# A change to a kernel

A Trainium2 kernel in raw Bass. Each change is traced through the code before it is run; then its result is given, and at the end why.

## The inputs

From the reference program:

~~~python
D_MODEL = 1024
BATCH = 1
SEQ = 1024
DEPTH = 2
HEAD_DIM = 64
GRID_W = 64
RMS_EPS = 1e-6
NEG = -1e30
A_HEADS = 8
B_HEADS = 8
DILATED_BRANCHES = ((128, 1), (512, 4), (2048, 16))
WIN_BLOCK = 128
NA_ROWS = 8
NA_COLS = 16
C_HEADS = 16
Q_LORA = 384
KV_LORA = 128
QK_NOPE = 64
QK_ROPE = 32
V_DIM = 64
ROPE_THETA = 10000.0
Q_BLOCK = 128
T5_BUCKETS = 32
T5_MAX_DIST = 1024
T5_HEADS = max(A_HEADS, C_HEADS)
D_FF = -(-8 * D_MODEL // (3 * 256)) * 256
N_EVEN = (DEPTH + 1) // 2
N_ODD = DEPTH // 2
kernel_name = "hybrid_dilated_natten_mla_encoder"
_drawn_inputs = setup_inputs
def setup_inputs(seed: int = 0) -> dict:
    key = jax.random.key(seed)
    ks = jax.random.split(key, 20)
    f32 = jnp.float32
    def w(k, shape, fan_in):
        return jax.random.normal(k, shape, f32) * (fan_in ** -0.5)
    def gain(k, shape):
        return 1.0 + 0.01 * jax.random.normal(k, shape, f32)
    mix_a_b = (A_HEADS + B_HEADS) * HEAD_DIM
    return {
        "x": jax.random.normal(ks[0], (BATCH, SEQ, D_MODEL), f32),
        "t5_table": 0.1 * jax.random.normal(ks[1], (T5_BUCKETS, T5_HEADS), f32),
        "attn_norm": gain(ks[2], (DEPTH, D_MODEL)),
        "ffn_norm": gain(ks[3], (DEPTH, D_MODEL)),
        "even_w_in": w(ks[4], (N_EVEN, D_MODEL, 3 * mix_a_b), D_MODEL),
        "na_rpb": 0.1 * jax.random.normal(ks[5], (N_EVEN, B_HEADS, 2 * NA_ROWS - 1, 2 * NA_COLS - 1), f32),
        "even_w_out": w(ks[6], (N_EVEN, mix_a_b, D_MODEL), mix_a_b),
        "odd_w_in": w(ks[7], (N_ODD, D_MODEL, Q_LORA + KV_LORA + QK_ROPE), D_MODEL),
        "mla_q_norm": gain(ks[8], (N_ODD, Q_LORA)),
        "mla_w_uq": w(ks[9], (N_ODD, Q_LORA, C_HEADS * (QK_NOPE + QK_ROPE)), Q_LORA),
        "mla_kv_norm": gain(ks[10], (N_ODD, KV_LORA)),
        "mla_w_uk": w(ks[11], (N_ODD, KV_LORA, C_HEADS * QK_NOPE), KV_LORA),
        "mla_w_uv": w(ks[12], (N_ODD, KV_LORA, C_HEADS * V_DIM), KV_LORA),
        "odd_w_out": w(ks[13], (N_ODD, C_HEADS * V_DIM, D_MODEL), C_HEADS * V_DIM),
        "ffn_w_gate": w(ks[14], (DEPTH, D_MODEL, D_FF), D_MODEL),
        "ffn_w_up": w(ks[15], (DEPTH, D_MODEL, D_FF), D_MODEL),
        "ffn_w_down": w(ks[16], (DEPTH, D_FF, D_MODEL), D_FF),
        "final_norm": gain(ks[17], (D_MODEL,)),
    }
def setup_inputs(seed=0):
    import zlib
    import numpy as np
    out = dict(_drawn_inputs(seed))
    spreads = {}
    factors = {'t5_table': 4.676,
     'attn_norm': 8.0,
     'ffn_norm': 5.646,
     'na_rpb': 4.706,
     'mla_q_norm': 8.0,
     'mla_kv_norm': 8.0,
     'final_norm': 5.748}
    for name, (base, spread) in spreads.items():
        noise = np.random.default_rng([zlib.crc32(name.encode()), seed]).standard_normal(out[name].shape)
        drawn = base * np.exp(spread * noise) if base else spread * noise
        out[name] = __import__('jax').numpy.asarray(drawn.astype(out[name].dtype))
    for name, factor in factors.items():
        out[name] = (out[name] * factor).astype(out[name].dtype)
    return out
~~~

## The kernel

This version passes the check below. Parts that the changes do not touch are left out, as marked.

~~~python
from contextlib import ExitStack
import concourse.bass as bass
from concourse import mybir
F32 = mybir.dt.float32
F32R = mybir.dt.float32r
ALU = mybir.AluOpType
ACT = mybir.ActivationFunctionType
P = 128
SEQ = 1024
DM = 1024
KT = DM // P
HALF = SEQ // 2
QB = SEQ // P
HD = 64
# ... lines 15 to 18 left out
QT, KVT, ROPE = 3, 1, 32
UQ = HD + ROPE
C_SCALE = float(UQ) ** -0.5
# ... lines 22 to 28 left out
NSTEP = 2 * QB
PAIRS = 8
TILES = PAIRS * NSTEP
# ... lines 32 to 60 left out
PHASES = [
# ... lines 62 to 70 left out
    ("attn_c", {"st0": 8 * PAIRS, "whi": 2 * PAIRS, "ws": 2 * PAIRS, "sw": QT * PAIRS}),
# ... lines 72 to 86 left out
def at(phase, sem, n, it=0, per=0):
    unit = 16 if sem in DMAS else 1
    v = (BASE[phase].get(sem, 0) + n) * unit
    return v if per == 0 else it * (per * unit) + v
def filler_even(t):
    pair, x = (t - 5) // NSTEP + 1, (t - 5) % NSTEP
# ... lines 93 to 104 stand in the diff
    return ap.rearrange("p (b c) -> p b c", c=P)
def build(nc, x, t5, gains, w_even, rpb, w_even_out, w_odd, w_uq, w_uk, w_uv, w_odd_out, w_gate, w_up,
          w_down, eye, flip, onehot, cos, sin, mask_b, out):
    ctx = ExitStack()
    with ctx:
        def sb(name, shape, dt):
            return ctx.enter_context(nc.sbuf_tensor(name, shape, dt))
        xT = sb("xT", [P, KT * SEQ], F32)
        stage = sb("stage", [P, 2, KT * P], F32)
        row = sb("row", [P, SEQ], F32)
        rstd = sb("rstd", [P, SEQ], F32)
        hT = sb("hT", [P, 2, KT, SEQ], F32R)
        W = sb("W", [P, 2, 2, KT * P], F32R)
        kq = sb("kq", [P, 9, SEQ], F32R)
        vv = sb("vv", [P, QB, 2, P], F32R)
        pt = sb("pt", [P, 6 * SEQ], F32R)
        eye_t = sb("eye_t", [P, P], F32)
        flip_t = sb("flip_t", [P, P], F32)
        ones = sb("ones", [P, P], F32)
        gain = sb("gain", [P, 44], F32)
        eps = sb("eps", [P, 1], F32)
# ... lines 126 to 131 stand in the diff
        PT = pt[:, :].rearrange("p (s k u q) -> p s k u q", s=2, k=QB, u=3)
        act = pt[:, 0:4 * SEQ].rearrange("p (f s t) -> p f s t", f=2, s=2)
        cos_t = stage[:, 1, :]
# ... lines 135 to 142 left out
        park = nc.dram_tensor("park", (P, KT * SEQ), F32, kind="Internal").ap()
        heads = nc.dram_tensor("heads", (DM, SEQ), F32, kind="Internal").ap()
        rel_a = nc.dram_tensor("rel_a", (8, REL), F32, kind="Internal").ap()
        rel_c = nc.dram_tensor("rel_c", (16, REL), F32, kind="Internal").ap()
# ... lines 147 to 153 stand in the diff
        xin = [stage[:, 0, :], stage[:, 1, :], row[:, :], rstd[:, :]]
        def plain(eng):
            eng.sem_inc(S["passed"], 1)
# ... lines 157 to 160 left out
        def even_ops(h):
            return [kq[:, 3 * (h % 3) + j, :] for j in range(3)]
        def latent_ops(h):
            if h % 3 == 0:
# ... lines 165 to 170 stand in the diff
            return a_window(t % QB)
        def even_bank(pair, n):
            return (psS[n // 2][:, n % 2 * HALF:(n % 2 + 1) * HALF] if n < 4 else psD[7 - n]) if pair == 0 else ps_p
        def c_bank(pair, n):
            if pair > 0:
                return ps_p
            return (psS[0][:, 0:HALF], psS[0][:, HALF:SEQ], psS[1][:, 0:HALF], psS[1][:, HALF:SEQ],
                    psT[0], psT[1], psD[3], psD[2])[n]
        block = ctx.enter_context(nc.Block())
        @block.sync
        def _(sp):
# ... lines 182 to 212 left out
            def rel_table(rel, t0, h, head):
                if h >= 2:
                    sp.wait_ge(S["biased"], t0 + QB * (h - 1))
# ... lines 216 to 225 left out
            def store_head(t0, g):
                pair, e, c = g // 8, g // 4 % 2, g % 4 * 256
                sp.wait_ge(S["o_sum"], t0 // 2 + g + 1)
                sp.dma_start(heads[pair * P + e * HD:pair * P + (e + 1) * HD, c:c + 256], o_out[:, g % 2, :])\
                    .then_inc(S[f"od{g % 2}"], 16)
            def early_heads(ph, t0, tiles):
                for b in range(2):
                    sp.wait_ge(S[f"od{b}"], 16 * (t0 // 4 + 4 * (tiles[-1] + 1)))
# ... lines 234 to 239 stand in the diff
            sp.wait_ge(S["pk"], at("load", "pk", 1))
            sp.wait_ge(S["nl"], at("norm_a0", "nl", 16))
# ... lines 242 to 253 stand in the diff
                        even_weights(n)
                if step == 9 and pair < 3:
                    rel_table(rel_a, 0, 2 * pair + 2, 2 * pair + 2)
# ... lines 257 to 262 left out
                if t == (PAIRS - 1) * NSTEP + 6:
                    sp.wait_ge(S["prod"], 6 * PAIRS)
                    early_heads("proj_0", 0, EARLY["proj_0"])
            def proj_weights(ph, w):
                sp.wait_ge(S["ws"], at(ph, "ws", 0))
                if ph == "proj_1":
                    sp.wait_ge(S["r_rot"], 6 * PAIRS)
# ... lines 270 to 289 left out
            load("latent", 4, w_odd[:, 4 * P:4 * P + ROPE].rearrange("(k p) c -> p k c", p=P))
# ... lines 291 to 295 left out
            uq = w_uq.rearrange("(k p) (h c) -> k p h c", p=P, c=UQ)
            def latent_weights(pair):
                sp.wait_ge(S["ws"], at("attn_c", "ws", 2 * pair))
                for k in range(QT):
                    sp.dma_start(stage[:, 0, k * P:(k + 1) * P].rearrange("p (h c) -> p h c", h=2),
                                 uq[k, :, 2 * pair:2 * pair + 2, 0:HD]).then_inc(S["st0"], 16)
                    o = (QT + k) * P
                    sp.dma_start(stage[:, 0, o:o + 2 * ROPE].rearrange("p (h c) -> p h c", h=2),
                                 uq[k, :, 2 * pair:2 * pair + 2, HD:UQ]).then_inc(S["st0"], 16)
                o = 2 * QT * P
# ... lines 306 to 320 stand in the diff
                    rel_table(rel_c, TILES, 2 * pair + 2, 2 * pair + 2)
                if step == 1 and 1 <= pair < PAIRS:
                    rel_table(rel_c, TILES, 2 * pair + 1, 2 * pair + 1)
                if t == (PAIRS - 1) * NSTEP + 6:
                    sp.wait_ge(S["prod"], 14 * PAIRS)
                    sp.wait_ge(S["scored"], TILES + 15 * QB)
# ... lines 327 to 329 left out
            for t in range(QB):
# ... lines 331 to 335 left out
        def _(pool):
# ... lines 337 to 342 left out
            def split(ph, n, w, free, it=0, per=0, cols=KT * P, dmas=1, buf=None, swap=None):
# ... lines 344 to 353 left out
                src, hi, lo = stage[:, b, 0:cols], wslot(w, 0)[:, 0:cols], wslot(w, 1)[:, 0:cols]
                plain(pool)
                pool.tensor_copy(hi, src).then_inc(S["whi"], 1)
                pool.wait_ge(S["whi"], at(ph, "whi", n + 1, it, per))
                pool.tensor_tensor(lo, src, hi.bitcast(F32), ALU.subtract).then_inc(S["ws"], 1)
# ... lines 359 to 364 left out
            def even_split(n, half):
                if half == 0:
                    pool.wait_ge(S[f"st{n % 2}"], at("even", f"st{n % 2}", n // 2 + 1))
                    if n >= 2:
                        pool.wait_ge(S["prod"], 2 * (n - 1))
                half_split("even", n, half, n % 2, n % 2, None)
            def latent_split(pair, half):
                if half == 0:
# ... lines 373 to 377 left out
                    if pair >= 2:
                        pool.wait_ge(S["prod"], 6 * PAIRS + 8 * (pair - 1))
                half_split("attn_c", pair, half, pair % 2, 0, None)
            def normalise(t0, t, window):
                s = score(t)[:, 0:window(t)[1]]
                pool.wait_ge(S["recip"], t0 + t + 1)
                pool.tensor_scalar(s, s, rden[:, t % 4:t % 4 + 1], 1.0, ALU.mult, ALU.mult).then_inc(S["normed"], 1)
            def split_heads(ph, n):
                j = BACK[ph][0][n]
                pool.wait_ge(S["ol0"], at(ph, "ol0", len(EARLY[ph])))
                hi, lo = hT[:, 0, j, :], hT[:, 1, j, :]
                pool.tensor_copy(hi, lo.bitcast(F32)).then_inc(S["eh"], 1)
                pool.wait_ge(S["eh"], at(ph, "eh", n + 1))
                pool.tensor_tensor(lo, lo.bitcast(F32), hi.bitcast(F32), ALU.subtract).then_inc(S["el"], 1)
# ... lines 392 to 426 left out
            for n in range(5):
                split("latent", n, n % 3, ("sc", n - 2, 0) if n >= 3 else None,
                      cols=KT * P if n < 4 else KT * ROPE)
# ... lines 430 to 445 left out
        def _(pe):
            def product(ps, h, ks, wop, rhs, norm=None):
                o = ps[:, h * HALF:(h + 1) * HALF]
                for n, k in enumerate(ks):
                    if norm in BACK:
                        if k in BACK[norm][1]:
                            pe.wait_ge(S["nl"], at(norm, "nl", BACK[norm][1].index(k) + 1))
# ... lines 453 to 499 left out
            def scores(t0, t, window, operands):
                k0, nk, _ = window(t)
# ... lines 502 to 510 left out
                mm.then_inc(S["scored"], 1)
# ... lines 512 to 522 left out
            def values(t0, g, window):
                k0, nk, _ = window(2 * g)
# ... lines 525 to 532 left out
                for j in range(nk // P):
                    for s in range(2):
                        mm = pe.matmul(blocks(ps_o[:, 0:256]), vv[:, k0 // P + j, g // 4 % 2, :],
# ... lines 536 to 538 left out
            def turn_v(t0, pair, h):
                n = t0 // 8 + 2 * pair + h
                pe.wait_ge(S["v_row"], n + 1)
                if h:
                    pe.wait_ge(S["v_lo"], n)
                elif pair:
                    pe.wait_ge(S["v_row"], n + 2)
                for j in range(4):
                    o = h * HALF + j * P
                    mm = pe.transpose(ps_p[:, j * P:(j + 1) * P], row[:, o:o + P], eye_t[:, :])
                mm.then_inc(S["v_turn"], 1)
            def even_product(pair, n, part):
                c, h = n // 2, n % 2
                if part == 0:
                    pe.wait_ge(S["ws"], at("even", "ws", 2 * (3 * pair + c) + 2))
# ... lines 554 to 563 stand in the diff
                for k in range(4 * part, 4 * part + 4):
                    if pair == 0 and c == 0:
                        pe.wait_ge(S["nl"], at("norm_a0", "nl", KT * h + k + 1))
# ... lines 567 to 569 left out
                if part:
                    mm.then_inc(S["prod"], 1)
            def even_operands(h):
                q, kh, kl = even_ops(h)
                return [(q, kh), (q, kl)]
            for n in range(6):
                even_product(0, n, 0)
                even_product(0, n, 1)
            for t in range(-1, TILES + 3):
                pair, step = t // NSTEP, t % NSTEP
# ... lines 580 to 589 stand in the diff
                if t >= 4 and t % 2 == 0:
                    values(0, (t - 4) // 2, window_even)
                if step in (2, 3) and 0 <= pair < PAIRS:
                    turn_v(0, pair, step - 2)
                if filler_even(t):
                    even_product(*filler_even(t))
# ... lines 596 to 606 left out
            def ffn(ph, norm):
                with pe.Fori(0, NFF, 1) as it:
                    for f in range(2):
                        for h, g in FFN_ORDER:
# ... lines 611 to 613 left out
                            sem = "pr" if g else "sl"
                            pe.wait_ge(S[sem], at(ph, sem, 2 * f + h - 1, it, 4))
# ... lines 616 to 648 left out
            for c in range(2, 5):
                pe.wait_ge(S["ws"], at("latent", "ws", c + 1))
                pe.wait_ge(S["raw"], at("latent", "raw", c - 1))
                for h in range(2):
                    mm = product(psS[c % 2], h, range(KT),
                                 lambda s, k, c=c: whalf(c % 3, s, k, P if c < 4 else ROPE), h_of)
                mm.then_inc(S["sc"], 1)
            mean_square("latent", [QT, KVT])
            def c_product(pair, n):
                kind, h = n // 2, n % 2
                if n == (0 if pair else 2):
                    pe.wait_ge(S["ws"], at("attn_c", "ws", 2 * pair + 2))
# ... lines 661 to 674 stand in the diff
                elif kind == 1:
                    pe.wait_ge(S["nl"], at("latent", "nl", 2 * QT))
                ks, off = ((3,), 2 * QT * P) if kind == 0 else ((3,), 2 * QT * P + P) if kind == 3 else \
                    (range(QT), QT * P if kind == 1 else 0)
                o = c_bank(pair, n)
                for i, k in enumerate(ks):
                    j = 0 if kind in (0, 3) else k
                    hi, lo = whalf(pair % 2, 0, j, off=off), whalf(pair % 2, 1, j, off=off)
                    pe.matmul(o, hi, h_of(0, k, h), start=i == 0, stop=False)
                    pe.matmul(o, hi, h_of(1, k, h), start=False, stop=False)
                    mm = pe.matmul(o, lo, h_of(0, k, h), start=False, stop=i == len(ks) - 1)
                mm.then_inc(S["prod"], 1)
            def c_operands(h):
                qh, ql, kh, kl = [x[0:UQ, :] for x in latent_ops(h)]
                return [(qh, kh), (qh, kl), (ql, kh)]
            for n in (2, 3, 0, 1, 4, 5, 6, 7):
                c_product(0, n)
            for t in range(-1, TILES + 3):
                pair, step = t // NSTEP, t % NSTEP
# ... lines 694 to 705 stand in the diff
                if t >= 4 and t % 2 == 0:
                    values(TILES, (t - 4) // 2, window_c)
                if step in (2, 3) and 0 <= pair < PAIRS:
                    turn_v(TILES, pair, step - 2)
                if filler_c(t):
                    c_product(*filler_c(t))
# ... lines 712 to 717 left out
            for t in range(QB):
# ... lines 719 to 727 left out
        def _(sc):
# ... lines 729 to 732 left out
            def root(ph, n, u, h, width):
                sc.wait_ge(S["sqm"], at(ph, "sqm", u))
                sc.activation(rstd[:, h * HALF:(h + 1) * HALF], psD[h][:, :], ACT.Sqrt,
                              bias=eps[:, 0:1], scale=1.0 / width).then_inc(S["sr"], 1)
# ... lines 737 to 740 left out
            def norm(ph, keep=True, park_x=False):
                if ph in AHEAD:
                    for j in range(KT):
# ... lines 744 to 746 left out
                        to = rstd[:, 0:HALF] if j == 0 else row[:, (j % 2) * HALF:(j % 2 + 1) * HALF]
                        sc.activation(to, x3[:, j, 0:HALF], ACT.Square).then_inc(S["sq"], 1)
# ... lines 749 to 772 left out
            def keep_p_hi(t0, t, window):
                nt = window(t)[1] // P
                cut = (nt + 1) // 2
                if t >= 3:
                    sc.wait_ge(S["pv"], t0 // 2 + (t - 3) // 2 + 1)
                for b, (j0, j1) in enumerate(((0, cut), (cut, nt))):
                    sc.wait_ge(S["turned"], 2 * (t0 + t) + b + 1)
                    sc.activation(PT[:, 0, j0:j1, t % 3, :], blocks(psT[b][:, 0:(j1 - j0) * P]), ACT.Copy)\
                        .then_inc(S["p_hi"], 1)
            def keep_o_lo(t0, g):
# ... lines 783 to 785 left out
                sc.activation(o_lo[:, :], ps_o[HD:P, 0:256], ACT.Copy).then_inc(S["o_lo"], 1)
            def keep_v_row(t0, pair, h, bank):
# ... lines 788 to 790 left out
                sc.activation(row[:, h * HALF:(h + 1) * HALF], bank, ACT.Copy).then_inc(S["v_row"], 1)
            def keep_v_hi(t0, pair, h):
# ... lines 793 to 796 left out
                sc.activation(vv[:, 4 * h:4 * h + 4, :, 0:HD],
                              ps_p[:, :].rearrange("p (k e d) -> p k e d", k=4, e=2), ACT.Copy).then_inc(S["v_hi"], 1)
            def even_evict(pair, n):
                c, h = n // 2, n % 2
# ... lines 801 to 819 stand in the diff
                pair, step = t // NSTEP, t % NSTEP
                if t and filler_even(t - 1) and filler_even(t - 1)[2]:
# ... lines 822 to 831 stand in the diff
                late = LATE[ph]
                for b in range(2):
# ... lines 834 to 842 left out
                for j in BACK[ph][1]:
                    if j not in late:
                        sc.wait_ge(S["ol0"], at(ph, "ol0", len(EARLY[ph])))
                    elif j == late[0]:
                        sc.wait_ge(S["ol1"], at(ph, "ol1", len(late)))
                    sc.activation(hT[:, 0, j, :], hT[:, 1, j, :].bitcast(F32), ACT.Copy).then_inc(S["nh"], 1)
            def ffn(ph):
                with sc.Fori(0, NFF, 1) as it:
                    for f in range(2):
                        for h in range(2):
                            c = slice(h * HALF, (h + 1) * HALF)
                            sc.wait_ge(S["sc"], at(ph, "sc", ffn_sc(f, h, 0), it, 8))
                            sc.wait_ge(S["al"], at(ph, "al", 2 * f + h - 1, it, 4))
                            sc.activation(row[:, c], psS[0][:, c], ACT.Silu).then_inc(S["sl"], 1)
                        for h in range(2):
                            c = slice(h * HALF, (h + 1) * HALF)
                            sc.wait_ge(S["pr"], at(ph, "pr", 2 * f + h + 1, it, 4))
                            sc.activation(act[:, f, 0, c], row[:, c], ACT.Copy).then_inc(S["ah"], 1)
# ... lines 861 to 866 left out
            for c in range(5):
                sc.wait_ge(S["sc"], at("latent", "sc", c + 1))
                sc.activation(x3[:, c, :], psS[c % 2][:, :], ACT.Copy).then_inc(S["raw"], 1)
# ... lines 870 to 883 left out
            sc.wait_ge(S["rp"], at("latent", "rp", 4))
            for h in range(3):
# ... lines 886 to 913 stand in the diff
                pair, step = t // NSTEP, t % NSTEP
                if t and filler_c(t - 1):
# ... lines 916 to 925 stand in the diff
            norm("norm_f1")
            ffn("ffn_1")
            norm("last", keep=False)
        @block.vector
        def _(ve):
# ... lines 931 to 939 left out
            for t in range(QB):
                ve.wait_ge(S["xt"], t + 1)
                ve.tensor_copy(x3[:, :, t * P:(t + 1) * P], blocks(psS[t % 2][:, :])).then_inc(S["xc"], 1)
# ... lines 943 to 947 left out
            def scaled(ph, u, h, src, g):
                ve.scalar_tensor_tensor(psD[2 + u % 2][:, :], src[:, h * HALF:(h + 1) * HALF],
                                        gain[:, g:g + 1], rstd[:, h * HALF:(h + 1) * HALF],
                                        ALU.mult, ALU.mult).then_inc(S["nt"], 1)
            def keep_lo(ph, u, j, h):
                c = slice(h * HALF, (h + 1) * HALF)
                ve.wait_ge(S["nh"], at(ph, "nh", u + 1))
                ve.tensor_tensor(hT[:, 1, j, c], psD[2 + u % 2][:, :], hT[:, 0, j, c].bitcast(F32),
                                 ALU.subtract).then_inc(S["nl"], 1)
# ... lines 957 to 971 left out
            def bias_scores(t0, t, window, wide):
                _, nk, off = window(t)
# ... lines 974 to 977 left out
                ve.wait_ge(S["scored"], t0 + t + 1)
# ... lines 979 to 987 left out
            def keep_p_lo(t0, t, window):
                nt = window(t)[1] // P
                cut = (nt + 1) // 2
                for b, (j0, j1) in enumerate(((0, cut), (cut, nt))):
                    ve.wait_ge(S["p_hi"], 2 * (t0 + t) + b + 1)
                    ve.tensor_tensor(PT[:, 1, j0:j1, t % 3, :], blocks(psT[b][:, 0:(j1 - j0) * P]),
                                     PT[:, 0, j0:j1, t % 3, :].bitcast(F32), ALU.subtract).then_inc(S["p_lo"], 1)
            def sum_o(t0, g):
# ... lines 996 to 998 left out
                ve.tensor_tensor(o_out[:, g % 2, :], ps_o[0:HD, 0:256], o_lo[:, :], ALU.add).then_inc(S["o_sum"], 1)
            def keep_v_lo(t0, pair, h):
                ve.wait_ge(S["v_hi"], t0 // 8 + 2 * pair + h + 1)
                v = vv[:, 4 * h:4 * h + 4, :, :]
                ve.tensor_tensor(v[:, :, :, HD:P], ps_p[:, :].rearrange("p (k e d) -> p k e d", k=4, e=2),
# ... lines 1004 to 1023 stand in the diff
                rows = "p (r c) -> p r c"
                off = xT[:, OFF_B:OFF_B + NROW * GRID]
                col = rstd[:, 0:GRID].unsqueeze(1).broadcast_to([P, NROW, GRID])
                ve.tensor_tensor(table(h)[:, 0:NROW * GRID].rearrange(rows, c=GRID),
                                 off.rearrange(rows, c=GRID), col, ALU.add).then_inc(S["b_tab"], 1)
                ve.tensor_tensor(table(h)[:, NROW * GRID:2 * NROW * GRID], off,
                                 rstd[:, GRID:(NROW + 1) * GRID], ALU.add).then_inc(S["b_tab"], 1)
                ve.wait_ge(S["b_tab"], 2 * (h - QB + 1))
            for n in range(4):
                even_evict(0, n)
            for t in range(TILES + 5):
                pair, step = t // NSTEP, t % NSTEP
                if t < TILES:
                    bias_scores(0, t, window_even, t < TILES // 2)
                if t and filler_even(t - 1) and filler_even(t - 1)[2] and filler_even(t - 1)[1] < 4:
                    even_evict(*filler_even(t - 1)[0:2])
                if step in (3, 4) and pair < PAIRS:
                    keep_v_lo(0, pair, step - 3)
                if 2 <= t < TILES + 2:
                    keep_p_lo(0, t - 2, window_even)
# ... lines 1044 to 1051 left out
            def proj(ph):
                for n, j in enumerate(BACK[ph][1]):
                    ve.wait_ge(S["nh"], at(ph, "nh", n + 1))
                    ve.tensor_tensor(hT[:, 1, j, :], hT[:, 1, j, :].bitcast(F32), hT[:, 0, j, :].bitcast(F32),
                                     ALU.subtract).then_inc(S["nl"], 1)
# ... lines 1057 to 1063 left out
            def ffn(ph):
                with ve.Fori(0, NFF, 1) as it:
                    for f in range(2):
                        for h in range(2):
# ... lines 1068 to 1074 left out
                            ve.tensor_tensor(act[:, f, 1, c], row[:, c], act[:, f, 0, c].bitcast(F32),
                                             ALU.subtract).then_inc(S["al"], 1)
# ... lines 1077 to 1089 left out
            def rotate(ph, it, per, src, n, temp):
                plain(ve)
                ve.stream_shuffle(temp[0:n, :], src, swap).then_inc(S["rp"], 1)
                ve.tensor_tensor(psS[0][0:n, :], src, cos_t[0:n, :], ALU.mult).then_inc(S["rp"], 1)
                ve.wait_ge(S["rp"], at(ph, "rp", 2, it, per))
                ve.tensor_tensor(temp[0:n, :], temp[0:n, :], xT[0:n, SIN:SIN + SEQ], ALU.mult)\
# ... lines 1096 to 1100 left out
            rotate("latent", 0, 0, x3[0:ROPE, 4, :], ROPE, x3[0:ROPE, 5, :])
# ... lines 1102 to 1105 left out
            for h in range(3):
                ve.wait_ge(S["kr_hi"], at("latent", "kr_hi", 3))
                kh, kl = latent_ops(h)[2:]
                ve.tensor_tensor(kl[HD:UQ, :], psS[0][0:ROPE, :], kh[HD:UQ, :].bitcast(F32), ALU.subtract)\
                    .then_inc(S["kr_lo"], 1)
            def c_evict(pair, n):
# ... lines 1112 to 1118 stand in the diff
                    ve.scalar_tensor_tensor(rq, rq, C_SCALE, cos_t[0:HD, cols], ALU.mult, ALU.mult)\
# ... lines 1120 to 1142 stand in the diff
                pair, step = t // NSTEP, t % NSTEP
                if t < TILES:
                    bias_scores(TILES, t, window_c, True)
                if t and filler_c(t - 1) and filler_c(t - 1)[1] < 6:
                    c_evict(*filler_c(t - 1))
                if step in (3, 4) and pair < PAIRS:
                    keep_v_lo(TILES, pair, step - 3)
                if 2 <= t < TILES + 2:
                    keep_p_lo(TILES, t - 2, window_c)
# ... lines 1152 to 1159 left out
            for h in range(2):
                reciprocal("last", h, h)
                for j in range(KT):
                    xm = x3[:, j, h * HALF:(h + 1) * HALF]
                    ve.scalar_tensor_tensor(xm, xm, gain[:, 32 + j:33 + j], rstd[:, h * HALF:(h + 1) * HALF],
                                            ALU.mult, ALU.mult).then_inc(S["nt"], 1)
# ... lines 1166 to 1224 left out
~~~

## The check

Each version is built for the chip and then run in the instruction-level simulator with its race detector on. The run must end, and the outputs must be finite and agree with the reference within bounds. A version can fail by a data race, a semaphore race, a deadlock, NaN or inf, wrong values, a read of memory that it has not written, or a refusal by the build. The simulator fills memory that was never written with NaN and refuses most reads of bytes that still belong to an earlier tile.

## Change 1, to the kernel above

~~~diff
--- before.py
+++ after.py
@@ -93,12 +93,17 @@
     if t >= 5 and pair < PAIRS and x < 12:
         return pair, x // 2, x % 2
     return None
-STEPS_C = {0: 0, 1: 1, 2: 2, 4: 3, 5: 4, 6: 5, 8: 6, 9: 7}
+STEPS_C = {0: 0, 1: 1, 3: 2, 5: 3, 7: 4, 8: 6, 9: 5, 10: 7}
 def filler_c(t):
-    pair, x = (t - 7) // NSTEP + 1, (t - 7) % NSTEP
-    if t >= 7 and pair < PAIRS and x in STEPS_C:
+    pair, x = (t - 6) // NSTEP + 1, (t - 6) % NSTEP
+    if t >= 6 and pair < PAIRS and x in STEPS_C:
         return pair, STEPS_C[x]
     return None
+def done_c(pair, n):
+    order = (0, 1, 2, 3, 4, 6, 5, 7) if pair else (2, 3, 0, 1, 4, 5, 6, 7)
+    return 6 * PAIRS + 8 * pair + order.index(n) + 1
+EV0_C, EV1_C = (4, 0, 8, 0, 12, 16), (0, 4, 0, 8, 0, 0)
+EV_EVEN, EV_C = 12 * PAIRS, (16, 8)
 def flipped(ap):
     return ap.rearrange("p (b c) -> p b c", c=P)[:, :, ::-1]
 def blocks(ap):
@@ -126,6 +131,7 @@
         mneg = sb("mneg", [P, 4], F32)
         den = sb("den", [P, 4], F32)
         rden = sb("rden", [P, 4], F32)
+        split_x = sb("split_x", [P, 2, HALF], F32R)
         o_lo = sb("o_lo", [HD, 256], F32)
         o_out = sb("o_out", [HD, 2, 256], F32)
         x3 = xT[:, :].rearrange("p (j t) -> p j t", j=KT)
@@ -147,7 +153,7 @@
         offs = nc.dram_tensor("offs", (8 * 15, PADW), F32, kind="Internal").ap()
         names = sorted({k for _, d in PHASES for k in d}
                        | {"scored", "biased", "exped", "recip", "normed", "turned", "p_hi", "p_lo", "pv", "o_lo", "o_sum",
-                          "od0", "od1", "prod", "k_hi", "k_lo", "q_hi", "q_lo", "r_rot", "r_hi", "r_lo", "v_row",
+                          "od0", "od1", "prod", "ev_hi", "ev_lo", "ev0", "ev1", "r_rot", "v_row",
                           "v_turn", "v_hi", "v_lo", "tb0", "tb1", "offs_in", "mask_in", "b_tab"}
                        | {"const", "setup", "passed", "xl0", "xl1", "xl2", "xl3", "scr", "toh"})
         S = {k: ctx.enter_context(nc.semaphore("s_" + k)) for k in names}
@@ -165,6 +171,9 @@
                 return [kq[:, j, :] for j in range(4)]
             j = 2 + 2 * (h % 3)
             return [hT[:, 0, j, :], hT[:, 1, j, :], hT[:, 0, j + 1, :], hT[:, 1, j + 1, :]]
+        row2 = row[:, :].rearrange("p (s t) -> p s t", s=2).bitcast(F32R)
+        def split_buf(n):
+            return row2 if n in (1, 3) else split_x[:, :, :]
         def window_even(t):
             return a_window(t % QB) if t < TILES // 2 else b_window(t % QB)
         def window_c(t):
@@ -234,6 +243,22 @@
                 for j in tiles:
                     sp.dma_start(hT[:, 1, j, :].bitcast(F32), heads[j * P:(j + 1) * P, :])\
                         .then_inc(S["ol0"], 16)
+            def move_even(pair, n):
+                c, h = n // 2, n % 2
+                cols, b, sem = slice(h * HALF, (h + 1) * HALF), split_buf(n), S[f"ev{n % 2}"]
+                sp.wait_ge(S["ev_lo"], 4 * pair + n + 1)
+                for e in range(2):
+                    q, kh, kl = even_ops(2 * pair + e)
+                    if 2 * pair + e >= 3:
+                        sp.wait_ge(S["scored"], QB * (2 * pair + e - 2))
+                    rows = slice(e * HD, (e + 1) * HD)
+                    if c == 0:
+                        for d in range(2):
+                            sp.dma_start(kh[d * HD:(d + 1) * HD, cols].bitcast(F32), b[rows, 0, :].bitcast(F32)).then_inc(sem, 16)
+                            sp.dma_start(kl[d * HD:(d + 1) * HD, cols].bitcast(F32), b[rows, 1, :].bitcast(F32)).then_inc(sem, 16)
+                    else:
+                        sp.dma_start(q[0:HD, cols].bitcast(F32), b[rows, 0, :].bitcast(F32)).then_inc(sem, 16)
+                        sp.dma_start(q[HD:P, cols].bitcast(F32), b[rows, 1, :].bitcast(F32)).then_inc(sem, 16)
             for n in range(3):
                 even_weights(n)
             sp.wait_ge(S["scr"], 48)
@@ -242,12 +267,16 @@
             rel_table(rel_a, 0, 0, 0)
             rel_table(rel_a, 0, 1, 1)
             sp.dma_start(rstd[:, 0:(NROW + 1) * GRID], mask_b[:, :]).then_inc(S["mask_in"], 16)
+            for n in range(4):
+                move_even(0, n)
             even_weights(3)
             even_weights(4)
             for t in range(TILES + 6):
                 pair, step = t // NSTEP, t % NSTEP
                 if t >= 6 and t % 2 == 0:
                     store_head(0, (t - 6) // 2)
+                if t and filler_even(t - 1) and filler_even(t - 1)[2] and filler_even(t - 1)[1] < 4:
+                    move_even(*filler_even(t - 1)[0:2])
                 if pair < PAIRS - 1 and step in (2, 4, 10):
                     n = 3 * pair + (5 if step == 2 else 6 if step == 4 else 7)
                     if n < 3 * PAIRS:
@@ -306,15 +335,37 @@
                 sp.dma_start(stage[:, 0, o:o + P], w_uk[:, pair * P:(pair + 1) * P]).then_inc(S["st0"], 16)
                 sp.dma_start(stage[:, 0, o + P:o + 2 * P], w_uv[:, pair * P:(pair + 1) * P])\
                     .then_inc(S["st0"], 16)
+            def move_c(pair, n):
+                kind, h = n // 2, n % 2
+                cols, b, sem = slice(h * HALF, (h + 1) * HALF), split_buf(n), S["ev0" if n == 5 else f"ev{n % 2}"]
+                if n == 5:
+                    b = split_x[:, :, :]
+                sp.wait_ge(S["ev_lo"], 4 * PAIRS + 6 * pair + n + 1)
+                for e in range(2):
+                    qh, ql, kh, kl = latent_ops(2 * pair + e)
+                    if 2 * pair + e >= 3:
+                        sp.wait_ge(S["scored"], TILES + QB * (2 * pair + e - 2))
+                    if kind == 0:
+                        rows, to, hi, lo = slice(e * HD, (e + 1) * HD), slice(0, HD), kh, kl
+                    elif kind == 1:
+                        rows, to, hi, lo = slice(e * ROPE, (e + 1) * ROPE), slice(HD, UQ), qh, ql
+                    else:
+                        rows, to, hi, lo = slice(e * HD, (e + 1) * HD), slice(0, HD), qh, ql
+                    sp.dma_start(hi[to, cols].bitcast(F32), b[rows, 0, :].bitcast(F32)).then_inc(sem, 16)
+                    sp.dma_start(lo[to, cols].bitcast(F32), b[rows, 1, :].bitcast(F32)).then_inc(sem, 16)
             latent_weights(0)
             sp.wait_ge(S["kr_lo"], at("latent", "kr_lo", 3))
             rel_table(rel_c, TILES, 0, 0)
             rel_table(rel_c, TILES, 1, 1)
+            for n in range(6):
+                move_c(0, n)
             latent_weights(1)
             for t in range(TILES + 6):
                 pair, step = t // NSTEP, t % NSTEP
                 if t >= 6 and t % 2 == 0:
                     store_head(TILES, (t - 6) // 2)
+                if t and filler_c(t - 1) and filler_c(t - 1)[1] < 6:
+                    move_c(*filler_c(t - 1))
                 if pair < PAIRS - 2 and step == 5:
                     latent_weights(pair + 2)
                 if step == 9 and pair < PAIRS - 1:
@@ -554,10 +605,8 @@
                     if pair:
                         if n == 0:
                             pe.wait_ge(S["v_lo"], 2 * pair)
-                        elif n < 3:
-                            pe.wait_ge(S["k_lo"], 8 * pair + 4 * n)
                         elif n < 5:
-                            pe.wait_ge(S["q_lo"], 4 * pair + 2 * (n - 2))
+                            pe.wait_ge(S["ev_lo"], 4 * pair + n)
                         else:
                             pe.wait_ge(S["v_row"], 2 * pair + 1)
                 o, w = even_bank(pair, n), (3 * pair + c) % 2
@@ -580,10 +629,12 @@
                 if t + 1 < TILES:
                     nxt = (t + 1) // NSTEP
                     if (t + 1) % NSTEP == 0:
-                        pe.wait_ge(S["k_lo"], 8 * nxt + 8)
-                        pe.wait_ge(S["q_lo"], 4 * nxt + 2)
-                    elif (t + 1) % NSTEP == 1:
-                        pe.wait_ge(S["q_lo"], 4 * nxt + 4)
+                        pe.wait_ge(S["ev0"], 16 * 12 * (nxt + 1))
+                        pe.wait_ge(S["ev1"], 16 * (12 * nxt + 8))
+                    elif t == 0:
+                        pe.wait_ge(S["ev_lo"], 4)
+                    elif (t + 1) % NSTEP == 4:
+                        pe.wait_ge(S["ev1"], 16 * 12 * (nxt + 1))
                     scores(0, t + 1, window_even, even_operands)
                 if 2 <= t < TILES + 2:
                     turn_scores(0, t - 2, window_even)
@@ -661,14 +712,14 @@
                 if pair:
                     if n == 0:
                         pe.wait_ge(S["v_lo"], 2 * (PAIRS + pair))
-                    elif n < 3:
-                        pe.wait_ge(S["k_lo"], 8 * PAIRS + 4 * pair + 2 * n)
                     elif n < 5:
-                        pe.wait_ge(S["r_lo"], 4 * pair + 2 * (n - 2))
-                    elif n < 7:
-                        pe.wait_ge(S["q_lo"], 4 * (PAIRS + pair) + 2 * (n - 4))
+                        pe.wait_ge(S["ev_lo"], 4 * PAIRS + 6 * pair + n)
+                    elif n == 6:
+                        pe.wait_ge(S["ev_lo"], 4 * PAIRS + 6 * pair + 5)
+                    elif n == 5:
+                        pe.wait_ge(S["v_row"], 2 * (PAIRS + pair) + 1)
                     else:
-                        pe.wait_ge(S["v_row"], 2 * (PAIRS + pair) + 1)
+                        pe.wait_ge(S["ev_lo"], 4 * PAIRS + 6 * pair + 6)
                 elif kind == 0:
                     pe.wait_ge(S["nl"], at("latent", "nl", 8))
                     pe.wait_ge(S["kr_lo"], at("latent", "kr_lo", 3))
@@ -694,12 +745,12 @@
                 if t + 1 < TILES:
                     nxt = (t + 1) // NSTEP
                     if (t + 1) % NSTEP == 0:
-                        pe.wait_ge(S["k_lo"], 8 * PAIRS + 4 * nxt + 4)
-                        pe.wait_ge(S["r_lo"], 4 * nxt + 2)
-                        pe.wait_ge(S["q_lo"], 4 * (PAIRS + nxt) + 2)
-                    elif (t + 1) % NSTEP == 1:
-                        pe.wait_ge(S["r_lo"], 4 * nxt + 4)
-                        pe.wait_ge(S["q_lo"], 4 * (PAIRS + nxt) + 4)
+                        pe.wait_ge(S["ev0"], 16 * (EV_EVEN + EV_C[0] * nxt + 12))
+                        pe.wait_ge(S["ev1"], 16 * (EV_EVEN + EV_C[1] * (nxt + 1)))
+                    elif t == 0:
+                        pe.wait_ge(S["ev_lo"], 4 * PAIRS + 6)
+                    elif (t + 1) % NSTEP == 4:
+                        pe.wait_ge(S["ev0"], 16 * (EV_EVEN + EV_C[0] * (nxt + 1)))
                     scores(TILES, t + 1, window_c, c_operands)
                 if 2 <= t < TILES + 2:
                     turn_scores(TILES, t - 2, window_c)
@@ -801,19 +852,15 @@
                 cols, o = slice(h * HALF, (h + 1) * HALF), even_bank(pair, n)
                 sc.wait_ge(S["prod"], 6 * pair + n + 1)
                 if c == 2:
+                    sc.wait_ge(S["ev1"], 16 * 12 * (pair + 1))
                     keep_v_row(0, pair, h, o)
                     return
-                for e in range(2):
-                    q, kh, _ = even_ops(2 * pair + e)
-                    if 2 * pair + e >= 3:
-                        sc.wait_ge(S["scored"], QB * (2 * pair + e - 2))
-                    if c == 0:
-                        for d in range(2):
-                            sc.activation(kh[d * HD:(d + 1) * HD, cols], o[e * HD:(e + 1) * HD, :], ACT.Copy)\
-                                .then_inc(S["k_hi"], 1)
-                    else:
-                        sc.activation(flipped(q[0:HD, cols]), blocks(o[e * HD:(e + 1) * HD, :]), ACT.Copy,
-                                      scale=HD ** -0.5).then_inc(S["q_hi"], 1)
+                sc.wait_ge(S[f"ev{h}"], 16 * (12 * pair + (8 if c else 0)))
+                to = split_buf(n)[:, 0, :]
+                if c == 0:
+                    sc.activation(to, o, ACT.Copy).then_inc(S["ev_hi"], 1)
+                else:
+                    sc.activation(flipped(to), blocks(o), ACT.Copy, scale=HD ** -0.5).then_inc(S["ev_hi"], 1)
             for n in range(6):
                 even_evict(0, n)
             for t in range(TILES + 5):
@@ -822,10 +869,10 @@
                     even_evict(*filler_even(t - 1)[0:2])
                 if step in (3, 4) and pair < PAIRS:
                     keep_v_hi(0, pair, step - 3)
+                if 2 <= t < TILES + 2:
+                    keep_p_hi(0, t - 2, window_even)
                 if t < TILES:
                     exp_scores(0, t, window_even)
-                if 2 <= t < TILES + 2:
-                    keep_p_hi(0, t - 2, window_even)
                 if t >= 5 and t % 2 == 1:
                     keep_o_lo(0, (t - 5) // 2)
             def gather_heads(ph, t0):
@@ -886,28 +933,27 @@
                 sc.activation(latent_ops(h)[2][HD:UQ, :], psS[0][0:ROPE, :], ACT.Copy)\
                     .then_inc(S["kr_hi"], 1)
             def c_evict(pair, n):
-                kind, h = n // 2, n % 2
-                cols, o = slice(h * HALF, (h + 1) * HALF), c_bank(pair, n)
+                kind, h, o = n // 2, n % 2, c_bank(pair, n)
                 if kind == 1:
                     sc.wait_ge(S["r_rot"], 6 * pair + 3 * h + 3)
                 else:
-                    sc.wait_ge(S["prod"], 6 * PAIRS + 8 * pair + (n + 1 if pair or n > 3 else n + 3))
+                    sc.wait_ge(S["prod"], done_c(pair, n))
                 if kind == 3:
+                    sc.wait_ge(S["ev1"], 16 * (EV_EVEN + EV_C[1] * (pair + 1)))
                     keep_v_row(TILES, pair, h, o)
                     return
-                for e in range(2):
-                    qh, _, kh, _ = latent_ops(2 * pair + e)
-                    if 2 * pair + e >= 3:
-                        sc.wait_ge(S["scored"], TILES + QB * (2 * pair + e - 2))
-                    rows = slice(e * HD, (e + 1) * HD)
-                    if kind == 0:
-                        sc.activation(kh[0:HD, cols], o[rows, :], ACT.Copy).then_inc(S["k_hi"], 1)
-                    elif kind == 1:
-                        sc.activation(flipped(qh[HD:UQ, cols]), blocks(o[e * ROPE:(e + 1) * ROPE, :]), ACT.Copy)\
-                            .then_inc(S["r_hi"], 1)
-                    else:
-                        sc.activation(flipped(qh[0:HD, cols]), blocks(o[rows, :]), ACT.Copy, scale=C_SCALE)\
-                            .then_inc(S["q_hi"], 1)
+                if n in (1, 3):
+                    sc.wait_ge(S["ev1"], 16 * (EV_EVEN + EV_C[1] * pair + EV1_C[n] - 4))
+                    to = row2[:, 0, :]
+                else:
+                    sc.wait_ge(S["ev0"], 16 * (EV_EVEN + EV_C[0] * pair + EV0_C[n] - 4))
+                    to = split_x[:, 0, :]
+                if kind == 0:
+                    sc.activation(to, o, ACT.Copy).then_inc(S["ev_hi"], 1)
+                elif kind == 1:
+                    sc.activation(flipped(to[0:HD, :]), blocks(o[0:HD, :]), ACT.Copy).then_inc(S["ev_hi"], 1)
+                else:
+                    sc.activation(flipped(to), blocks(o), ACT.Copy, scale=C_SCALE).then_inc(S["ev_hi"], 1)
             for n in range(8):
                 c_evict(0, n)
             for t in range(TILES + 5):
@@ -916,10 +962,10 @@
                     c_evict(*filler_c(t - 1))
                 if step in (3, 4) and pair < PAIRS:
                     keep_v_hi(TILES, pair, step - 3)
+                if 2 <= t < TILES + 2:
+                    keep_p_hi(TILES, t - 2, window_c)
                 if t < TILES:
                     exp_scores(TILES, t, window_c)
-                if 2 <= t < TILES + 2:
-                    keep_p_hi(TILES, t - 2, window_c)
                 if t >= 5 and t % 2 == 1:
                     keep_o_lo(TILES, (t - 5) // 2)
             gather_heads("proj_1", TILES)
@@ -1004,20 +1050,14 @@
                                  v[:, :, :, 0:HD].bitcast(F32), ALU.subtract).then_inc(S["v_lo"], 1)
             def even_evict(pair, n):
                 c, h = n // 2, n % 2
-                cols, o = slice(h * HALF, (h + 1) * HALF), even_bank(pair, n)
-                for e in range(2):
-                    q, kh, kl = even_ops(2 * pair + e)
-                    rows = slice(e * HD, (e + 1) * HD)
-                    if c == 0:
-                        for d in range(2):
-                            ve.wait_ge(S["k_hi"], 8 * pair + 4 * h + 2 * e + 2)
-                            ve.tensor_tensor(kl[d * HD:(d + 1) * HD, cols], o[rows, :], kh[0:HD, cols].bitcast(F32),
-                                             ALU.subtract).then_inc(S["k_lo"], 1)
-                    else:
-                        ve.wait_ge(S["q_hi"], 4 * pair + 2 * h + e + 1)
-                        ve.scalar_tensor_tensor(flipped(q[HD:P, cols]), blocks(o[rows, :]), HD ** -0.5,
-                                                flipped(q[0:HD, cols]).bitcast(F32), ALU.mult, ALU.subtract)\
-                            .then_inc(S["q_lo"], 1)
+                o, b = even_bank(pair, n), split_buf(n)
+                ve.wait_ge(S["ev_hi"], 4 * pair + n + 1)
+                if c == 0:
+                    ve.tensor_tensor(b[:, 1, :], o, b[:, 0, :].bitcast(F32), ALU.subtract).then_inc(S["ev_lo"], 1)
+                else:
+                    ve.scalar_tensor_tensor(flipped(b[:, 1, :]), blocks(o), HD ** -0.5,
+                                            flipped(b[:, 0, :]).bitcast(F32), ALU.mult, ALU.subtract)\
+                        .then_inc(S["ev_lo"], 1)
             def build_b(h):
                 ve.wait_ge(S["mask_in"], 16)
                 ve.wait_ge(S["offs_in"], 32 * (h - QB + 1))
@@ -1112,7 +1152,7 @@
                 kind, h = n // 2, n % 2
                 cols, o = slice(h * HALF, (h + 1) * HALF), c_bank(pair, n)
                 if kind == 1:
-                    ve.wait_ge(S["prod"], 6 * PAIRS + 8 * pair + (n + 1 if pair else n - 1))
+                    ve.wait_ge(S["prod"], done_c(pair, n))
                     rq, other = o[0:HD, :], rstd[0:HD, cols]
                     ve.scalar_tensor_tensor(other, o[HD:P, :], C_SCALE, xT[0:HD, SIN + h * HALF:SIN + (h + 1) * HALF],
                                             ALU.mult, ALU.mult).then_inc(S["r_rot"], 1)
@@ -1120,23 +1160,17 @@
                         .then_inc(S["r_rot"], 1)
                     ve.wait_ge(S["r_rot"], 6 * pair + 3 * h + 2)
                     ve.tensor_tensor(rq, rq, other, ALU.add).then_inc(S["r_rot"], 1)
-                for e in range(2):
-                    qh, ql, kh, kl = latent_ops(2 * pair + e)
-                    rows = slice(e * HD, (e + 1) * HD)
-                    if kind == 0:
-                        ve.wait_ge(S["k_hi"], 8 * PAIRS + 4 * pair + 2 * h + e + 1)
-                        ve.tensor_tensor(kl[0:HD, cols], o[rows, :], kh[0:HD, cols].bitcast(F32), ALU.subtract)\
-                            .then_inc(S["k_lo"], 1)
-                    elif kind == 1:
-                        ve.wait_ge(S["r_hi"], 4 * pair + 2 * h + e + 1)
-                        ve.tensor_tensor(flipped(ql[HD:UQ, cols]), blocks(o[e * ROPE:(e + 1) * ROPE, :]),
-                                         flipped(qh[HD:UQ, cols]).bitcast(F32), ALU.subtract)\
-                            .then_inc(S["r_lo"], 1)
-                    else:
-                        ve.wait_ge(S["q_hi"], 4 * (PAIRS + pair) + 2 * h + e + 1)
-                        ve.scalar_tensor_tensor(flipped(ql[0:HD, cols]), blocks(o[rows, :]), C_SCALE,
-                                                flipped(qh[0:HD, cols]).bitcast(F32), ALU.mult, ALU.subtract)\
-                            .then_inc(S["q_lo"], 1)
+                b = row2 if n in (1, 3) else split_x[:, :, :]
+                ve.wait_ge(S["ev_hi"], 4 * PAIRS + 6 * pair + n + 1)
+                if kind == 0:
+                    ve.tensor_tensor(b[:, 1, :], o, b[:, 0, :].bitcast(F32), ALU.subtract).then_inc(S["ev_lo"], 1)
+                elif kind == 1:
+                    ve.tensor_tensor(flipped(b[0:HD, 1, :]), blocks(o[0:HD, :]),
+                                     flipped(b[0:HD, 0, :]).bitcast(F32), ALU.subtract).then_inc(S["ev_lo"], 1)
+                else:
+                    ve.scalar_tensor_tensor(flipped(b[:, 1, :]), blocks(o), C_SCALE,
+                                            flipped(b[:, 0, :]).bitcast(F32), ALU.mult, ALU.subtract)\
+                        .then_inc(S["ev_lo"], 1)
             for n in range(6):
                 c_evict(0, n)
             for t in range(TILES + 5):
~~~

### Trace

1. Hunks, in order.
 - `STEPS_C`, `filler_c`: start at t=6, with 6 before 5. `done_c`, `EV*` constants are new.
 - `split_x` [P,2,512] F32R is new. Semaphores k/q/r hi/lo go; `ev_hi`, `ev_lo`, `ev0`, `ev1` come. `row2` is a view of `row`.
 - sync: `move_even`, `move_c` copy split halves from `split_x`/`row2` into `kq`/`hT`.
 - tensor: waits become `ev_lo`, `ev0`, `ev1`.
 - scalar: evicts write the split buffer; `keep_p_hi` moves before `exp_scores`.
 - vector: evicts write `b[:, 1]`; `prod` wait becomes `done_c`.

2. Space, bytes per partition: xT 32768, stage 8192, row 4096, rstd 4096, hT 65536, W 16384, kq 36864, vv 8192, pt 24576 give 200704. eye, flip, ones add 1536; gain, eps, mneg, den, rden 228; o_lo 1024; o_out 2048: 205540. `split_x` adds 4096: 209636. The Trainium skill's SBUF page gives about 208 KiB usable, so a little over 3,000 remain.

3. Even counts. A c=0 move issues 2·2·2=8 DMAs, a c=1 move 4. n=0,2 go to `ev0`, n=1,3 to `ev1`: 12 each per pair, and 8 pairs give `EV_EVEN`=96. Pair 0: scalar n=0 waits ev0≥0, n=2 waits 16·8, n=3 waits ev1 16·8, n=4 waits ev1 16·12. Pair 3: n=0 waits 16·36, n=2 16·44. Each refill of a buffer follows the landing of all its previous DMAs. Can a later batch fill a count early? A later batch needs its `ev_lo`, hence `ev_hi`, hence the scalar wait on the full earlier batch. This respects the Trainium skill's DMA page, which warns about two DMAs sharing a semaphore: every awaited value is a whole batch total.

4. Contents. kh and kl are written to both 64-row halves, q to 0:64 hi and 64:128 lo, exactly as the removed lines did. The flip stays inside 128-column blocks, so h=0 covers query blocks 0–3. Tensor at (t+1)%16==0 waits ev0 16·12·(nxt+1) (n=0,2) and ev1 16·(12nxt+8) (n=1); at ==4 ev1 16·12·(nxt+1) (n=3). Block 4 is the first reader of the second half. Closed.

5. PSUM of even pair 0: n=0..3 occupy psS. Scores 0 follow ev0=192, ev1=128; before scores 1 there is `pe.wait_ge(S["ev_lo"], 4)`. For pair>0, `ps_p` reuse for n=1..4 waits ev_lo 4·pair+n; ev_lo implies scalar's read through ev_hi. n=5 waits v_row.

6. Slot reuse in `kq`: head hh waits `scored` QB·(hh−2), so heads through hh−3 are finished, and those scores themselves followed their moves. Head 3 waits 8, reached by scores tile 7, issued on tensor at t=6; sync reaches the first move at t=7. No cycle there.

7. `row` is now shared by `row2` and V rows. Does n=1 overwrite V before `turn_v` reads it? Even: turn_v runs at steps 2,3; n=1's evict is at step 9. Scalar's `keep_v_hi` at steps 3,4 reads the transposed bank, so it must follow v_turn; its wait line is left out. In the other direction `keep_v_row` waits ev1 for the whole pair, so the DMAs reading row2 are over. Vector's write to row2's second half is ordered through ev_hi.

8. C counts: 4 DMAs a move. n=0,2,4,5 on ev0 give 16; n=1,3 on ev1 give 8; `EV_C` agrees. Pair 0: n=0 waits 96+0, n=2 96+4, n=4 96+8, n=5 96+12; n=3 ev1 96+4; n=6 ev1 96+8. `move_c` sends n=5 from split_x on ev0, and scalar chooses split_x for 5, vector likewise. Consistent.

9. Order 6 before 5. `done_c(pair,6)` is 48+8·pair+6 and n=5 gets 7, matching STEPS_C. ev_hi and ev_lo skip kind 3, so n<6 still count 0..5 in order. Pair 0 order (2,3,0,1,4,...) matches the tensor loop. `ps_p`: n=6 waits ev_lo +5, n=5 waits v_row 2(8+pair)+1, n=7 ev_lo +6. Each releases the preceding tenant.

10. C readiness: n=4 product at step 13, evict and move at step 14; tensor at step 15 waits ev0 96+16nxt+12 and ev1 96+8(nxt+1). n=5 product step 15, evict and move at step 0 of the next pair; the wait before block 4 asks ev0 96+16(nxt+1). `ev_lo` 38 at t=0 frees psS[1] and psT. Rope rows: scalar and vector write only 0:64, and moves read e·32 up to 64, so no unwritten bytes.

11. Deadlock by sync order. Sync step 5 in C waits ws 2(pair+2), that is the split of pair+1 done; tensor at step 6 needs the same ws. That places the split before the first filler, though the pool loop lines are left out. Step 14's store waits o_sum of an earlier group, vector's step 13. Even step 10 weights come after move n=1 (step 9) and need the split after prod n=1 (step 8), before tensor's step 15 wait. No cycle is visible.

12. Scalar reorder: `keep_p_hi(t-2)` waits `turned`, issued on tensor in iteration t after scores(t+1). Does that need exp(t)? turn(t−2) uses normalise(t−2), whose exp ran at scalar t−2; scores(t+1) share a parity with t−1, whose exp ran at t−1. The exact waits in `scores` are left out, yet nothing printed needs exp(t).

13. Legality: moves are F32-to-F32 through bitcast on sync, so no cast, which the Trainium skill's DMA page reserves to GpSimd. Vector subtractions take one PSUM and one SBUF input. Rounded F32R bytes pass unchanged through the copies; whether a builder checks the producer dtype, the Trainium skill does not say.

14. C destinations in hT 4..7: latent products read them on tensor before prod, and move_c follows ev_lo, after prod. Late `early_heads` waits 15·QB scores, after head 14's moves.

15. Weighing: the riskiest new access is scalar's and vector's writing of row2 over V rows and over in-flight DMA reads; the ev1 waits, with keep_v_hi preceding, close it. Left-out waits and the F32R copy leave some risk. The forecast is a pass.

Verdict before the run: it passes the check (chance of passing: 77 in 100).

### Result

The version passed the check. It also gave the right result on a Trainium2 chip.

## Why change 1 passed

A near version failed with a data race:

~~~text
PsumBankConflict: PSUM bank conflict (core 0): PE WRITE(psS1) and the earlier DVE READ(psS1) both use PSUM bank 3, partitions 0-31, and nothing orders them: the earlier instruction is DVE instruction #52 and engine PE is only synchronized with DVE instructions through #51.
[cut]
~~~

From that version to this one:

~~~diff
--- before.py
+++ after.py
@@ -632,4 +632,6 @@
                         pe.wait_ge(S["ev0"], 16 * 12 * (nxt + 1))
                         pe.wait_ge(S["ev1"], 16 * (12 * nxt + 8))
+                    elif t == 0:
+                        pe.wait_ge(S["ev_lo"], 4)
                     elif (t + 1) % NSTEP == 4:
                         pe.wait_ge(S["ev1"], 16 * 12 * (nxt + 1))
@@ -746,4 +748,6 @@
                         pe.wait_ge(S["ev0"], 16 * (EV_EVEN + EV_C[0] * nxt + 12))
                         pe.wait_ge(S["ev1"], 16 * (EV_EVEN + EV_C[1] * (nxt + 1)))
+                    elif t == 0:
+                        pe.wait_ge(S["ev_lo"], 4 * PAIRS + 6)
                     elif (t + 1) % NSTEP == 4:
                         pe.wait_ge(S["ev0"], 16 * (EV_EVEN + EV_C[0] * (nxt + 1)))
~~~

The easiest place to break is pair 0, where `even_bank` puts product n=3 in the second half of `psS[1]`. Vector's last read of it is the subtract counted as the fourth `ev_lo`. Scores tile 0 waits only for `ev0` at 192 (n=0 and n=2) and `ev1` at 16·8 = 128 (n=1). The wait for n=3's moves now comes only before tile 4. Tile 1, issued at t=0, writes `psS[1]`, so it needs its own wait: `pe.wait_ge(S["ev_lo"], 4)`. That value also covers scalar's read, since vector waits `ev_hi` 4 first.

The near version lacks that line, and its message names PE WRITE(psS1) against DVE READ(psS1) in bank 3, with PE synchronised only through #51. The message prints no source line, but the printed waits place #52: `ev0` at 192 needs n=2's moves, which follow sync's wait for the third `ev_lo`, so #51 is n=2's subtract, and vector's loop issues n=3's subtract, the last read of that half of `psS[1]`, directly after it. In the kernel before the change, `pe.wait_ge(S["q_lo"], 4 * nxt + 4)` before tile 1 protected the bank.

The deciding rule comes from the message and the Trainium skill's PSUM page: two engines on one bank and quadrant must be ordered, and the chip does not arbitrate.

The split buffers hold because every scalar refill waits for whole batches: 12 DMAs per semaphore per even pair, 16 and 8 per C pair.

The trace in hindsight. Step 5 decided it: it placed products 0 to 3 in `psS`, set `ev0`=192 and `ev1`=128 before scores 0, and quoted the `ev_lo` 4 wait before scores 1, the line whose absence raised the near version's conflict. The recount gives 209636 bytes, and 12, 12, 16 and 8 DMAs per pair. Steps 7, 11 and 12 leaned on left-out waits (`keep_v_hi`, the pool loop, `scores`), and step 13 left the F32R copies open. The pass settles these for the build and the simulator, and the chip run gave the right result.

To carry over. When a change replaces per-eviction waits by DMA-completion waits placed at the first reader of the data, check separately that each PSUM bank's last read is awaited before the next matmul writes that bank, which may come several tiles earlier.
